# A change to a kernel

A Trainium2 kernel in raw Bass. Each change is traced through the code before it is run; then its result is given, and at the end why.

## The inputs

From the reference program:

~~~python
D_MODEL = 1024
BATCH = 1
SEQ = 1024
DEPTH = 2
QBLOCK = 128
WINDOW = 128
EPS = 1e-6
ROPE_THETA = 10000.0
MLA_HEADS = D_MODEL // 128
MLA_Q_RANK = D_MODEL // 4
MLA_KV_RANK = D_MODEL // 8
MLA_NOPE = 64
MLA_ROPE = 32
MLA_V = 64
SWA_HEADS = D_MODEL // 128
SWA_KV_HEADS = SWA_HEADS // 4
SWA_HEAD_DIM = 64
FOX_HEADS = D_MODEL // 64
FOX_HEAD_DIM = 64
FOX_WIDTH = FOX_HEADS * FOX_HEAD_DIM
FORGET_BIAS_INIT = 2.0
EVEN_WIDTH = MLA_HEADS * MLA_V + SWA_HEADS * SWA_HEAD_DIM
EVEN_SPLITS = (MLA_Q_RANK, MLA_KV_RANK, MLA_ROPE, SWA_HEADS * SWA_HEAD_DIM,
               SWA_KV_HEADS * SWA_HEAD_DIM, SWA_KV_HEADS * SWA_HEAD_DIM, EVEN_WIDTH)
ODD_SPLITS = (FOX_WIDTH, FOX_WIDTH, FOX_WIDTH, FOX_HEADS, FOX_WIDTH)
N_EVEN = (DEPTH + 1) // 2
N_ODD = DEPTH // 2
DEPTH_2 = 1
MIX_WIDTH = D_MODEL
MLSTM_WIDTH = D_MODEL // 2
MLSTM_HEADS = 4
MLSTM_HEAD_DIM = MLSTM_WIDTH // MLSTM_HEADS
CHUNK = 64
CONV_WIDTH = 4
POOL_WIDTH = MIX_WIDTH - MLSTM_WIDTH
MEM_LEN = 256
def setup_inputs(seed=0):
    out = dict(first_inputs(seed))
    for name, value in second_inputs(seed + 1).items():
        if name != "x":
            out[name + "_2"] = value
    return out
def setup_inputs(seed=0):
    import zlib
    import numpy as np
    out = dict(_drawn_inputs(seed))
    spreads = {}
    factors = {'e_g_in': 3.056,
     'e_g_q_a': 8.0,
     'e_g_kv_a': 8.0,
     'e_sinks': 36.514,
     'b_i_2': 64.0,
     'head_norm_g_2': 4.912,
     'router_bias_2': 2.912,
     'ln_moe_b_2': 2.853,
     'o_g_in': 8.0,
     'o_b_f': 5.364,
     'pool_scale_2': 3.677}
    for name, (base, spread) in spreads.items():
        noise = np.random.default_rng([zlib.crc32(name.encode()), seed]).standard_normal(out[name].shape)
        drawn = base * np.exp(spread * noise) if base else spread * noise
        out[name] = __import__('jax').numpy.asarray(drawn.astype(out[name].dtype))
    for name, factor in factors.items():
        out[name] = (out[name] * factor).astype(out[name].dtype)
    return out
~~~

## The kernel

This version passes the check below. Parts that the changes do not touch are left out, as marked.

~~~python
from contextlib import ExitStack
import concourse.bass as bass
from concourse import mybir
F32 = mybir.dt.float32
BF16 = mybir.dt.bfloat16
I32 = mybir.dt.int32
U32 = mybir.dt.uint32
ALU = mybir.AluOpType
ACT = mybir.ActivationFunctionType
AXX = mybir.AxisListType.X
MUL, ADD, SUB, MAX, MIN = ALU.mult, ALU.add, ALU.subtract, ALU.max, ALU.min
S = 1024
D = 1024
NT = 8
# ... lines 15 to 34 left out
C_TR = 752
C_EB = 880
C_TI = 896
C_N = 904
CAP = 256
LIMIT = 192
# ... lines 41 to 44 left out
    def __init__(self, sem, base=0):
        self.sem, self.base, self.n = sem, base, 0
# ... lines 47 to 60 left out
    def wait_ge(self, event, value):
        if value > self.seen.get(id(event), 0):
            self.eng.wait_ge(event.sem, event.base + value)
            self.seen[id(event)] = value
class Chain:
    def __init__(self, eng, sem):
        self.eng, self.sem, self.n = eng, sem, 0
# ... lines 68 to 70 left out
    def done(self):
        self.eng.wait_ge(self.sem, self.n)
def program(nc, x, positions, e_g_in, e_w_in, e_g_q_a, e_w_q_up, e_g_kv_a, e_w_kv_up, e_sinks, e_w_out,
# ... lines 74 to 78 left out
    with ctx:
        def event(name):
            return Event(ctx.enter_context(nc.semaphore(name)))
        vec, act, pe, pool, sync = nc.vector, nc.scalar, nc.tensor, nc.gpsimd, nc.sync
        A = ctx.enter_context(nc.sbuf_tensor("arena", [128, 52920], F32))
        PS = ctx.enter_context(nc.psum_tensor("banks", [128, 4096], F32))
        identb = ctx.enter_context(nc.sbuf_tensor("identb", [128, 128], BF16))
        maskq = ctx.enter_context(nc.sbuf_tensor("maskq", [128, 128], BF16))
        IDX = ctx.enter_context(nc.sbuf_tensor("slots", [128, 32], I32))
        PUT = ctx.enter_context(nc.sbuf_tensor("places", [128, 32], I32))
# ... lines 89 to 109 left out
        CST = area(C_N)
# ... lines 111 to 115 left out
        def bank(b, n=1):
            return PS[:, 512 * b:512 * (b + n)]
        def cols(buf, t):
            return buf[:, :, 128 * t:128 * t + 128]
        def tiled(buf, k):
            return buf.rearrange("p (k c) -> p k c", k=k)
# ... lines 122 to 127 left out
        def mm(o, a, b, start, stop):
            return pe.matmul(o, a, b, start=start, stop=stop)
# ... lines 130 to 166 left out
        V = Waits(vec)
        C = Waits(act)
        P = Waits(pe)
        G = Waits(pool)
        Y = Waits(sync)
        vs = Chain(vec, c_v.sem)
# ... lines 173 to 192 left out
        def load(dst, src, event):
            sync.dma_start(dst, src, allow_slow_non_contiguous=True).then_inc(event.sem, 16)
        def load_k(dst, src, event):
            sync.dma_start(dst, src.rearrange("(k p) c -> p k c", p=128)).then_inc(event.sem, 16)
# ... lines 197 to 247 left out
        def dve_constants():
            V.wait_ge(d_c, 16)
            vec.tensor_copy(identb[:, :], ident).then_inc(const_done.sem, 1)
            vec.tensor_copy(maskq[:, :], CST[:, C_MQ:C_MQ + 128]).then_inc(const_done.sem, 1)
# ... lines 252 to 268 left out
        def dve_angles_2():
# ... lines 270 to 282 left out
            vec.tensor_scalar(kk, kk, -3.1415925, 3.1415925, MAX, MIN).then_inc(angles_done.sem, 1)
# ... lines 284 to 292 left out
        def turn_tile(src, n, b4=4, b5=5):
            for half in range(2):
                view = bank(b4 if half == 0 else b5)
                for j in range(4):
                    k = 4 * half + j
                    m = tr(view[:, 128 * j:128 * j + 128], src[:, 128 * k:128 * k + 128])
                m.then_inc(n.sem, 1)
# ... lines 300 to 341 left out
        def act_entry():
            act_entry_squares(0)
            act_entry_squares(1)
            for i in range(NT + 2):
# ... lines 346 to 353 left out
                if i < NT:
                    C.wait_ge(x_turned, 2 * i + 1)
                    act.activation(HT[:, 0:4, 128 * i:128 * i + 128], tiled(bank(4), 4), ACT.Copy).then_inc(ht_a.sem, 1)
# ... lines 357 to 458 left out
        def act_queries():
            meet(C, entry_over)
            for i in range(NT + 1):
                if i < NT:
# ... lines 463 to 467 left out
                    act.activation(VM[:, i, :], gb, ACT.Copy, scale=0.5).then_inc(v_out.sem, 1)
                if i >= 1:
                    t = i - 1
                    C.wait_ge(q_turned, 2 * t + 1)
                    act.activation(QT8[0:96, 0:4, 128 * t:128 * t + 128], tiled(bank(4)[0:96, :], 4),
                                   ACT.Copy).then_inc(qt_a.sem, 1)
# ... lines 474 to 584 left out
        def act_pairs(st, exponentials, filler):
            for s in range(st.n + 1):
                if s < st.n:
                    exponentials(s)
                if s >= 1:
                    for dst, src in turned_out(st, C, s - 1, 0):
                        act.activation(dst, src, ACT.Copy).then_inc(pt_a.sem, 1)
                filler(s)
                if s >= 1:
                    for dst, src in turned_out(st, C, s - 1, 1):
                        act.activation(dst, src, ACT.Copy).then_inc(pt_a.sem, 1)
                    if s % 4 == 0 and st.by_act(("o", s // 4 - 1)):
                        st.turned(C, ("o", s // 4 - 1))
                        C.wait_ge(og_done, st.og + s // 4 - 1)
                        act.activation(st.GRT, bank(5), ACT.Copy).then_inc(pt_a.sem, 1)
        def dve_pairs(st, largest, gate, gate_ready, filler):
            for s in range(st.n + 2):
# ... lines 602 to 620 left out
                if 1 <= s <= st.n:
                    for h in range(2):
                        for dst, src in turned_out(st, V, s - 1, h):
                            vec.tensor_copy(dst, src).then_inc(pt_v.sem, 1)
# ... lines 625 to 631 left out
        def act_gate(src, u, free):
            C.wait_ge(gate_done, free)
            act.activation(GE[u % 2][:, 0:128], src, ACT.Tanh, scale=0.5).then_inc(f_a.sem, 1)
        def dve_gate(dst, src, u, f):
            V.wait_ge(f_a, f)
            vec.scalar_tensor_tensor(dst, GE[u % 2][:, 0:128], 1.0, src, ADD, MUL).then_inc(gate_done.sem, 1)
# ... lines 638 to 643 left out
        MLA_UNITS = [("g", 0), ("g", 1), ("k", 0), ("g", 2), ("k", 1)] + [("g", t) for t in range(3, 8)]
# ... lines 645 to 651 left out
        def pe_mla_unit(q, u):
            kind, n = MLA_UNITS[u]
# ... lines 654 to 677 left out
        def act_mla_unit(q, u):
            C.wait_ge(f_pe, mla.f + 10 * q + u + 1)
            zb = mla_bank(q, u)
            kind, n = MLA_UNITS[u]
# ... lines 682 to 692 left out
        def dve_mla_unit(q, u):
            kind, n = MLA_UNITS[u]
# ... lines 695 to 733 left out
        def dve_mla_largest(s):
            n, a8 = 128 * (s % 8 + 1), at8[s % 6]
            for h in range(2):
                V.wait_ge(s_done, mla.s + 2 * s + h + 1)
                vec.tensor_reduce(a8[:, h:h + 1], bank(2 * h, 2)[:, 0:n], AXX, MAX, negate=True).then_inc(mx_done.sem, 1)
# ... lines 739 to 771 left out
        def pe_swa_unit(unit, b, free):
            P.wait_ge(f_a, swa_fa + free)
            P.wait_ge(gate_done, swa_g + swa_gates(free))
            kind, q, j = unit
# ... lines 776 to 790 left out
        def act_swa_unit(unit, b):
            kind, q, j = unit
# ... lines 793 to 799 left out
            elif kind == "v":
                act.activation(VS[:, j, :], bank(b)[:, 0:128], ACT.Copy, scale=0.5).then_inc(f_a.sem, 1)
            elif kind == "q":
                C.wait_ge(ws_done, 8 * (q - 1))
                act.activation(QS[q % 2][:, 512 * j:512 * j + 512], bank(b), ACT.Copy, scale=0.125).then_inc(f_a.sem, 1)
            else:
                act_gate(bank(b)[:, 0:128], 8 * q + j, swa_g + 8 * q + j - 1)
        def dve_swa_unit(unit, b):
            kind, q, j = unit
# ... lines 809 to 872 left out
        def act_swa():
# ... lines 874 to 876 left out
            for s in range(32 + 3):
# ... lines 878 to 887 left out
                if 1 <= s <= 32:
# ... lines 889 to 893 left out
                    act.activation(tiled(PW[i % 8], 2)[:, :, lo:256], tiled(bank(4 + k % 2), 2)[:, :, lo:256],
                                   ACT.Copy).then_inc(sw_out.sem, 1)
                for unit in swa_steps(s)[1:]:
                    act_swa_unit(unit, swa_bank(unit))
                if s >= 6 and s % 4 == 2:
# ... lines 899 to 902 left out
                    act.activation(GRTS, bank(4 + k % 2), ACT.Copy).then_inc(sw_out.sem, 1)
# ... lines 904 to 972 left out
        def act_turned(st, t):
            C.wait_ge(x_turned, st.turn + 2 * t + 1)
            act.activation(HT[:, 0:4, 128 * t:128 * t + 128], tiled(bank(4), 4), ACT.Copy).then_inc(ht_a.sem, 1)
# ... lines 976 to 1016 left out
            def bank(self, p, i):
                return bank((7 * (p - self.first) + i) % 4)
        def pe_pair(st, p, i):
            n = p - st.first
            e = st.lefts[n % 2]
            left, right = ((st.rows(2 * p, 0), st.weight(0, 0)), (st.rows(2 * p, 1), st.weight(1, 0)), (e[1], st.right[1]),
# ... lines 1023 to 1032 left out
            if i == 2:
                P.wait_ge(st.right_v, 2)
                P.wait_ge(st.left, n + 1)
# ... lines 1036 to 1047 left out
        def pe_out_pairs(st, names, before, more=None, ahead=None):
# ... lines 1049 to 1073 left out
        def act_pair_first(st, p):
# ... lines 1075 to 1078 left out
            act.activation(st.p1, st.bank(p, 0), ACT.Copy).then_inc(st.p1_done.sem, 1)
        def act_pairs_rms(st, before, stored, made=0, ahead=None):
# ... lines 1081 to 1094 left out
        def act_pair_scale(st, t, xb):
            x_landed(C, xb, t)
            act.activation(XB[t % 3], XB[t % 3], ACT.Copy, scale=ALPHA).then_inc(st.scaled.sem, 1)
        def act_pairs_ln(st, before, xb, ahead=None, between=None):
# ... lines 1099 to 1112 left out
        def dve_pair_right(st):
            vec.tensor_tensor(st.right[0], st.weight(0, 1), st.weight(0, 0), SUB).then_inc(st.right_v.sem, 1)
            V.wait_ge(st.right_v, 1)
            vec.tensor_tensor(st.right[1], st.weight(1, 1), st.right[0], SUB).then_inc(st.right_v.sem, 1)
# ... lines 1117 to 1141 left out
        def dve_pairs_rms(st, names, before, xb, gains, made=0):
# ... lines 1143 to 1166 left out
        def pool_left_pair(st, p):
# ... lines 1168 to 1176 left out
            pool.tensor_tensor(e[2], a12, e[1], SUB).then_inc(st.left.sem, 1)
        def pool_pairs(st, names, before, xb, root_of):
# ... lines 1179 to 1183 left out
            for p in range(st.first, 4):
                n = p - st.first
                a, b = XB[2 * p % 3], XB[(2 * p + 1) % 3]
                if n == 0:
# ... lines 1188 to 1190 left out
                    pool.tensor_tensor(st.weight(0, 1), st.weight(1, 1), st.weight(0, 1), SUB).then_inc(st.right_p.sem, 1)
                for t in (2 * p, 2 * p + 1):
# ... lines 1193 to 1196 left out
                    if t == 2 * p:
                        G.wait_ge(st.p1_done, n + 1)
                        pool.tensor_tensor(a[:, 0:512], a[:, 0:512], st.p1, ADD).then_inc(st.added.sem, 1)
                        if n == 0:
                            G.wait_ge(st.right_v, 2)
                            pool.tensor_tensor(st.right[2], st.weight(1, 0), st.right[1], SUB).then_inc(st.right_p.sem, 1)
# ... lines 1203 to 1229 left out
        def act_shares(i, dst, b):
            C.wait_ge(shares_made, i + 1)
            act.activation(dst, b, ACT.Copy).then_inc(shares_out.sem, 1)
# ... lines 1233 to 1262 left out
        RIGHT = [tiled(WR[3][:, 0:2048], 4), tiled(WR[3][:, 2048:4096], 4), tiled(A[:, X0:X0 + 2048], 4)]
# ... lines 1264 to 1403 left out
        def act_fox_unit(unit):
# ... lines 1405 to 1407 left out
            act.activation((QF, KF)[j][0][:, 512 * n:512 * n + 512], fox_bank(unit), ACT.Copy,
                           scale=(0.125, 1.0)[j]).then_inc(ring_a.sem, 1)
        def pe_quad(n, j, part=0, parts=1):
# ... lines 1411 to 1413 left out
            left, right = ((w[0][0], right_part(0, 0)), (e[1], RIGHT[1]), (w[0][1], right_part(1, 0)), (e[0], RIGHT[0]),
# ... lines 1415 to 1440 left out
        def act_quad_first(n):
# ... lines 1442 to 1445 left out
            act.activation(c11, bank(6 + 7 * n % 2), ACT.Copy, scale=f).then_inc(quad_a.sem, 1)
        def act_gate_tanh(q):
            for n in range(2):
                C.wait_ge(quad_v, 14 * q + (7, 5)[n])
                C.wait_ge(gates_done, 2 * q - 1 + n)
                act.activation(GX[n], OT[:, q, 512 * n:512 * n + 512], ACT.Tanh, scale=0.5).then_inc(tanh_done.sem, 1)
# ... lines 1452 to 1472 left out
        def pool_left(n):
# ... lines 1474 to 1483 left out
            pool.tensor_tensor(e[2], w[0][1], e[1], SUB).then_inc(left_made.sem, 1)
        def pool_right():
            b11, b12, b21, b22 = right_part(0, 0), right_part(0, 1), right_part(1, 0), right_part(1, 1)
            pool.tensor_tensor(RIGHT[0], b12, b11, SUB).then_inc(right_made.sem, 1)
            G.wait_ge(right_made, 1)
            pool.tensor_tensor(RIGHT[1], b22, RIGHT[0], SUB).then_inc(right_made.sem, 1)
            stored_all(G)
            G.wait_ge(right_made, 2)
            pool.tensor_tensor(RIGHT[2], b21, RIGHT[1], SUB).then_inc(right_made.sem, 1)
            G.wait_ge(ff_proj, 2)
            fox_made(G, ("k", 0, 1))
            pool.tensor_tensor(b12, b22, b12, SUB).then_inc(right_made.sem, 1)
# ... lines 1496 to 1624 left out
        def act_fox():
# ... lines 1626 to 1634 left out
            for u in range(FOX_STEPS):
# ... lines 1636 to 1638 left out
                if u % 2:
                    C.wait_ge(vt_turned, u)
                    C.wait_ge(st_pv, u - 1)
                    act.activation(VF[:, 0:4, :], tiled(bank(4), 4), ACT.Copy).then_inc(vt_a.sem, 1)
                    C.wait_ge(vt_turned, u + 1)
                    act.activation(VF[:, 4:8, :], tiled(bank(5), 4), ACT.Copy).then_inc(vt_a.sem, 1)
# ... lines 1645 to 1721 left out
        def dve_fox():
# ... lines 1723 to 1731 left out
            vec.scalar_tensor_tensor(e, lf, -1.0, lf, MUL, MAX).then_inc(ff_biased.sem, 1)
# ... lines 1733 to 1821 left out
        class Units:
# ... lines 1823 to 1830 left out
            def bank(self, key):
                return bank(6 + self.of[key][0] % 2)
# ... lines 1833 to 1837 left out
            def emptied(self, eng, key):
                _, by, n = self.of[key]
# ... lines 1840 to 1864 left out
        PSC = stats(4)
# ... lines 1866 to 1970 left out
        def act_mix_tanh(h, w):
            C.wait_ge(conv_done, 2 * h + w + 1)
            C.wait_ge(silu_done, 2 * h + w)
            act.activation(EX, CV[h % 2][w], ACT.Tanh, scale=0.5).then_inc(conv_exp.sem, 1)
        def act_mix_qk(h, w, n):
# ... lines 1976 to 1978 left out
            act.activation(zb[:, 3 + 512 * n:515 + 512 * n], mix.bank(("qk"[w], h, n)), ACT.Copy).then_inc(f_a.sem, 1)
        def act_mix_vo(h, t):
# ... lines 1981 to 1985 left out
            act.activation(VO[h % 2][:, t, 130:258], zb[:, 128:256], ACT.Tanh, scale=0.5).then_inc(f_a.sem, 1)
# ... lines 1987 to 2075 left out
        def dve_mix_gates_1():
# ... lines 2077 to 2087 left out
            vec.scalar_tensor_tensor(EXg, LF, -1.0, LF, MUL, MAX).then_inc(gate_step.sem, 1)
# ... lines 2089 to 2122 left out
        def dve_mix_states():
            V.wait_ge(gate_act, 2)
            so_b = tiled(SO[0:4, :], 1).to_broadcast([4, 4, 8])
            vec.tensor_tensor(tiled(SO4[0:4, :], 4), so_b, tiled(CST[0:4, C_BD:C_BD + 32], 4), MUL).then_inc(gate_step.sem, 1)
# ... lines 2127 to 2184 left out
        def act_mixer():
# ... lines 2186 to 2201 left out
            for s in range(32 + 3):
# ... lines 2203 to 2206 left out
                if s >= 3:
# ... lines 2208 to 2210 left out
                    act.activation(OT[:, h, 128 * t:128 * t + 128], bank(4)[:, 0:128], ACT.Copy).then_inc(hn_out.sem, 1)
# ... lines 2212 to 2313 left out
        def act_pools(s):
            for piece in POOLS.get(s, ()):
                if piece[0] == "u":
# ... lines 2317 to 2322 left out
                    act.activation(UP[1 - g % 2][:, 512 * n:512 * n + 512], mix.bank(piece), ACT.Copy).then_inc(f_a.sem, 1)
                else:
                    g = piece[1]
                    C.wait_ge(z_done, 24)
                    for n in range(2):
                        mix.made(C, ("pm", g, n))
                        act.activation(OT[:, 4 + g, 512 * n:512 * n + 512], mix.bank(("pm", g, n)), ACT.Identity,
                                       scale=PSC[:, g:g + 1]).then_inc(f_a.sem, 1)
        def dve_pools(s):
            for piece in POOLS.get(s - 1, ()):
                g = piece[1]
                if piece[0] == "u" and piece[2] == 1:
# ... lines 2335 to 2349 left out
                    vec.scalar_tensor_tensor(UM[g % 2][:, 16:1024], cur[:, 16:1024], 1.0 / win, u[:, 16:1024], MUL,
                                             SUB).then_inc(pool_in.sem, 1)
# ... lines 2352 to 2381 left out
        def dve_pairs_ln(st, names, before, gains, stored, per=16):
# ... lines 2383 to 2450 left out
        XR = [tiled(scr(40, 2048), 4), tiled(scr(48, 2048), 4), tiled(A[:, X0:X0 + 2048], 4)]
# ... lines 2452 to 2463 left out
        def pe_cross_quad(n):
            landed(P, f"cross {n // 2}")
            e = XL[n % 2]
            for i in range(7):
                left, right = ((cross_columns(n, 0, 0), cross_rows(0, 0)), (cross_columns(n, 0, 1), cross_rows(1, 0)), (e[1], XR[1]),
# ... lines 2469 to 2484 left out
        def act_cross_quad(n):
            C.wait_ge(qx_made, 7 * n + 1)
            act.activation(cross_places(n)[0], bank(7 * n % 4), ACT.Copy, scale=1.0 / 16.0).then_inc(qx_first.sem, 1)
# ... lines 2488 to 2507 left out
        def pool_cross():
# ... lines 2509 to 2511 left out
            pool.tensor_tensor(XR[0], cross_rows(0, 1), cross_rows(0, 0), SUB).then_inc(qx_right.sem, 1)
            G.wait_ge(qx_right, 1)
            pool.tensor_tensor(XR[1], cross_rows(1, 1), XR[0], SUB).then_inc(qx_right.sem, 1)
            G.wait_ge(qx_right, 2)
            pool.tensor_tensor(XR[2], cross_rows(1, 0), XR[1], SUB).then_inc(qx_right.sem, 1)
            pool.tensor_tensor(cross_rows(0, 1), cross_rows(1, 1), cross_rows(0, 1), SUB).then_inc(qx_right.sem, 1)
            for n in range(4):
# ... lines 2519 to 2524 left out
                gs(pool.tensor_tensor(e[1], e[0], a11, SUB))
                gs(pool.tensor_tensor(a21, a11, a21, SUB))
                gs.done()
                pool.tensor_tensor(e[2], a12, e[1], SUB).then_inc(qx_left.sem, 1)
# ... lines 2529 to 2546 left out
        def pe_cross_ahead():
# ... lines 2548 to 2550 left out
            for t in range(2):
                P.wait_ge(mem_a, 2 * t)
                turn_tile(MEM[:, t, :], mem_turned)
# ... lines 2554 to 2556 left out
        def pe_cross():
# ... lines 2558 to 2574 left out
            for s in range(NT + 2):
# ... lines 2576 to 2585 left out
                if 1 <= s <= NT:
# ... lines 2587 to 2590 left out
                    turn_tile(PX[t % 2], px_turned)
# ... lines 2592 to 2605 left out
        def act_cross_values(g, c):
            if c % 2 == 0:
                C.wait_ge(xv_done, 8 * g + c + 1)
                act.activation(OT[:, c, 512 * g:512 * g + 512], bank(6), ACT.Copy).then_inc(ox_a.sem, 1)
# ... lines 2610 to 2613 left out
        def act_cross_ahead():
            for t in range(2):
                for half in range(2):
                    C.wait_ge(mem_turned, 2 * t + half + 1)
                    act.activation(MT[:, 4 * half:4 * half + 4, 128 * t:128 * t + 128], tiled(bank(4 + half), 4),
                                   ACT.Copy).then_inc(mem_a.sem, 1)
        def act_cross():
            meet(C, out3_over)
            for j in range(2):
                for c in range(4):
                    xu.made(C, ("k", j, c))
                    act.activation(KX[:, 4 * j + c, :], xu.bank(("k", j, c))[:, 0:256], ACT.Copy).then_inc(f_a.sem, 1)
            for n in range(4):
                act_cross_quad(n)
            for s in range(NT + 2):
                for c in CROSS_VALUES.get(s, ())[:2]:
                    act_cross_values(*c)
                if 1 <= s <= NT:
                    t = s - 1
                    C.wait_ge(px_turned, 2 * t + 1)
                    act.activation(HT[:, 0:4, 128 * t:128 * t + 128], tiled(bank(4), 4), ACT.Copy).then_inc(px_a.sem, 1)
# ... lines 2635 to 2644 left out
        def dve_cross():
# ... lines 2646 to 2654 left out
            for s in range(NT + 2):
                if s < NT:
                    V.wait_ge(xs_done, s + 1)
                    vec.tensor_reduce(ent8[s % 3][:, 0:4], tiled(bank(2 * (s % 2), 2), 4), AXX, MAX,
# ... lines 2659 to 2686 left out
        IO = scr(0.5625, 128)
# ... lines 2688 to 2696 left out
        def sp_out4():
# ... lines 2698 to 2709 left out
            load(IO, cst[:, C_N:C_N + 128], d_r)
# ... lines 2711 to 2734 left out
        def rt(n):
            r_at[0] += n
            assert r_at[0] <= 24 * KW
            return SCR[:, r_at[0] - n:r_at[0]]
        SCO, SEL_, GWt, CH = rt(128), rt(128), rt(128), rt(128)
        M1, N1, M2, N2, TT = [rt(32) for _ in range(5)]
# ... lines 2741 to 2755 stand in the diff
        def act_route():
# ... lines 2757 to 2777 stand in the diff
            vs.done()
            vs(vec.reciprocal(SCO, SCO))
            vs.done()
            vs(vec.tensor_tensor(v3(SEL_, 16), v3(SCO, 16), tiled(RBs, 1).to_broadcast([128, 8, 16]), ADD))
            vs.done()
            sv = v3(SEL_, 4)
            def lane(a, i):
                return v3(a, 4)[:, :, i]
            vs(vec.tensor_tensor(M1, sv[:, :, 0], sv[:, :, 1], MAX))
            vs(vec.tensor_tensor(N1, sv[:, :, 0], sv[:, :, 1], MIN))
            vs(vec.tensor_tensor(M2, sv[:, :, 2], sv[:, :, 3], MAX))
            vs(vec.tensor_tensor(N2, sv[:, :, 2], sv[:, :, 3], MIN))
            vs.done()
            vs(vec.tensor_tensor(TT, M1, M2, MIN))
            vs(vec.tensor_tensor(N1, N1, N2, MAX))
            vs(vec.tensor_tensor(M1, M1, M2, MAX))
            vs.done()
            vs(vec.tensor_tensor(TT, TT, N1, MAX))
# ... lines 2796 to 2798 left out
            vs(vec.tensor_reduce(GM, v3(TT, 4), AXX, MAX))
            vs.done()
            vs(vec.tensor_tensor(v3(EQ, 4), v3(TT, 4), v3(GM, 1).to_broadcast([128, 8, 4]), ALU.is_equal))
            vs(vec.tensor_tensor(v3(NE, 4), v3(TT, 4), v3(GM, 1).to_broadcast([128, 8, 4]), ALU.is_lt))
            b4 = BT.rearrange("p (g i j) -> p g i j", i=4, j=3)
            s4 = SEL_.rearrange("p (g i) -> p g i", i=4)
            for i in range(3):
                n = 3 - i
                one = s4[:, :, i:i + 1].to_broadcast([128, 32, n])
                vs(vec.tensor_tensor(b4[:, :, i + 1:4, i], one, s4[:, :, i + 1:4], ALU.is_ge))
                vs(vec.tensor_tensor(b4[:, :, i, i:3], s4[:, :, i + 1:4], one, ALU.is_gt))
            vs.done()
            vs(vec.tensor_tensor(FR[:, 0:8], lane(NE, 0), lane(NE, 1), MUL))
            vs(vec.tensor_copy(lane(IGr, 0), lane(EQ, 0)))
            vs(vec.tensor_tensor(lane(IGr, 1), lane(EQ, 1), lane(NE, 0), MUL))
            vs.done()
            vs(vec.tensor_reduce(RK, BT.rearrange("p (g j) -> p g j", j=3), AXX, ADD))
            vs(vec.tensor_tensor(lane(IGr, 2), lane(EQ, 2), FR[:, 0:8], MUL))
            vs(vec.tensor_tensor(FR[:, 8:16], FR[:, 0:8], lane(NE, 2), MUL))
# ... lines 2818 to 2855 stand in the diff
            vs.done()
            vs(vec.tensor_reduce(D12[:, 0:8], v3(FAR, 16), AXX, MIN))
            vs(vec.tensor_reduce(D12[:, 8:16], v3(TMP, 16), AXX, MAX))
            vs.done()
            vs(vec.tensor_scalar(COL, D12, 1.0 / 128.0, -0.49609375, MUL, ADD))
            vs.done()
            vs(vec.tensor_scalar(COL, COL, MAGIC, None, ADD))
# ... lines 2863 to 2884 stand in the diff
            vs.done()
            vs(vec.reciprocal(GM, GM))
            vs.done()
            vs(vec.tensor_scalar(GM, GM, 1.0 / ALPHA, None, MUL))
            vs.done()
            vs(vec.tensor_tensor(v3(GWt, 16), v3(GWt, 16), v3(GM, 1).to_broadcast([128, 8, 16]), MUL))
            for i_ in range(2):
                vs(vec.tensor_tensor(v3((TMP, FAR)[i_], 16), v3(SLOT, 16),
                                     v3(D12[:, 8 * i_:8 * i_ + 8], 1).to_broadcast([128, 8, 16]), ALU.is_equal))
            vs.done()
            for i_ in range(2):
                vs(vec.tensor_tensor((TMP, FAR)[i_], (TMP, FAR)[i_], GWt, MUL))
            vs.done()
            for i_ in range(2):
# ... lines 2899 to 2909 stand in the diff
        YS = [scr(48, 1024), scr(52, 1024), scr(20, 1024)]
        OTf = [OT[:, k, :] for k in range(8)]
        XG = OTf[0:4]
        XT = [tiled(A[:, 12288 + 2048 * i:12288 + 2048 * i + 8 * NS], 8) for i in range(2)]
        d_xg = [event(f"rows_landed_{i}") for i in range(4)]
        d_put = event("rows_added_to_tokens")
        xg_turned, xt_a, xt_v = event("rows_turned"), event("rows_out_by_act"), event("rows_out_by_dve")
# ... lines 2917 to 2925 left out
        def gather(j):
            c = block_of(j)
            G.wait_ge(xg_turned, 2 * (j - 3))
            pool.indirect_dma_start(out=XG[j % 4], out_offset=None, in_=x4,
                                    in_offset=bass.IndirectOffsetOnAxis(ap=IDX[:, c:c + 1].bitcast(U32), axis=0)
                                    ).then_inc(d_xg[j % 4].sem, 16)
        def pool_moe():
# ... lines 2933 to 2935 left out
            G.wait_ge(r_index, 2)
            for j in range(4):
                gather(j)
            for y in range(8):
                for j in range(3 * y + 4, min(3 * y + 7, 24)):
                    gather(j)
                for i in range(3 * y, 3 * y + 3):
# ... lines 2943 to 2946 left out
                    pool.indirect_dma_start(out=x5, out_offset=bass.IndirectOffsetOnAxis(
                        ap=PUT[:, c:c + 1].bitcast(U32), axis=0), in_=YS[i % 3], in_offset=None,
                        compute_op=ADD).then_inc(d_put.sem, 16)
        def sp_moe():
# ... lines 2951 to 2955 left out
            for x in range(1, 16):
                Y.wait_ge(gu_done, x)
                if x + 3 < 16:
                    load_expert(x + 3)
                if x + 1 < 16:
                    Y.wait_ge(dn_done, 3 * ((x - 1) // 2 + 1))
# ... lines 2962 to 2970 stand in the diff
            P.wait_ge(d_d[x % 2], 16 * (x // 2 + 1))
            P.wait_ge(ys_a, i - 1)
            P.wait_ge(ys_v, i - 1)
            for n in range(2):
# ... lines 2975 to 2980 stand in the diff
                P.wait_ge(ys_a, i - 1)
                P.wait_ge(ys_v, i - 1)
                for n in range(2):
                    for k in range(2):
                        for side in range(2):
                            m = mm(bank((2, 6)[i % 2] + n)[64 * side:64 * side + 64, :],
# ... lines 2987 to 2989 left out
        def pe_moe():
            meet(P, out4_over)
            P.wait_ge(r_exp, 1)
            P.wait_ge(r_index, 2)
            for j in range(2):
                pe_moe_turn(j)
            for x in range(17):
                y = x // 2
                if x < 16:
                    landed(P, f"expert {x}")
                    P.wait_ge(xt_a, 3 * y + 2 + x % 2)
                    P.wait_ge(xt_v, 3 * y + 2 + x % 2)
# ... lines 3002 to 3008 left out
                    m.then_inc(gu_done.sem, 1)
                if x == 0:
                    pe_slot_gates()
                    P.wait_ge(gs_done, 1)
                if x < 15:
# ... lines 3014 to 3021 stand in the diff
                eng.wait_ge(gu_done, 2 * y)
                for side in range(2):
                    m = copy(XT[side][:, k0:k0 + 4, 128:192], tiled(src, 4)[:, :, 64 * side:64 * side + 64])
            else:
                x = 2 * y + j % 3 // 2
                eng.wait_ge(gu_done, x - 1)
                m = copy(XT[x % 2][:, k0:k0 + 4, 0:128], tiled(src, 4))
# ... lines 3029 to 3035 stand in the diff
        def moe_downs(x):
            y = (x - 1) // 2
            return [] if x < 1 else [3 * y + 1, 3 * y + 2] if (x - 1) % 2 else [3 * y]
        def act_moe():
            meet(C, out4_over)
            C.wait_ge(r_index, 2)
            for j in range(2):
                act_moe_turned(j)
            for x in range(17):
                if x < 16:
# ... lines 3046 to 3052 stand in the diff
                    C.wait_ge(dn_done, i + 1)
                    C.wait_ge(gs_done, 1)
# ... lines 3055 to 3065 stand in the diff
                dve_moe_turned(j)
            dve_slot_gates()
            for x in range(17):
                if x < 16:
                    ge = GEX[x % 2]
                    V.wait_ge(ge_exp, x + 1)
                    vs(vec.scalar_tensor_tensor(ge, ge, 1.0, bank(0)[:, 0:2 * NS], ADD, MUL))
                    vs.done()
# ... lines 3074 to 3088 stand in the diff
        fb_z, fb_h, fb_t, fb_tc, fb_y, fb_add, fb_x = (
            e.again() for e in (proj_done, ht_done, xg_turned, xt_a, dn_done, res_done, ge_exp))
        fb_end, fb_st, fb_step, fb_x4 = event("all_summed"), event("all_stored"), event("all_step"), event("all_tokens_landed")
        vf = Chain(vec, fb_step.sem)
        gw3 = v3(GWt, 16)
        HS = [scr(40 + 2 * i, 512) for i in range(2)]
        HF = [scr(44 + 2 * i, 256) for i in range(2)]
        def sp_all():
            Y.wait_ge(d_put, 384)
            Y.wait_ge(xg_turned, 48)
# ... lines 3099 to 3136 left out
        def act_all():
            for i in range(128):
                C.wait_ge(fb_z, i + 1)
                C.wait_ge(fb_t, i - 1)
                act.activation(HS[i % 2][:, 256:512], bank(6 + i % 2)[:, 0:256], ACT.Exp, scale=-1.0).then_inc(fb_x.sem, 1)
                C.wait_ge(fb_t, i + 1)
                C.wait_ge(fb_y, i - 1)
                act.activation(HF[i % 2], bank(4 + i % 2)[:, 0:256], ACT.Copy).then_inc(fb_tc.sem, 1)
        def dve_all():
# ... lines 3146 to 3162 left out
            vec.memset(GSL, 0.0).then_inc(fb_end.sem, 1)
# ... lines 3164 to 3170 left out
        def sp_last():
            Y.wait_ge(d_put, 384)
            Y.wait_ge(xg_turned, 48)
# ... lines 3174 to 3185 left out
        def act_last():
            for t in range(NT):
                s = lnst[t % 3]
                C.wait_ge(mean_scaled, t + 1)
                act.activation(OTf[t], OTf[t], ACT.Identity, scale=s[:, 15:16], bias=s[:, 16:17]).then_inc(last_norm.sem, 1)
# ... lines 3191 to 3298 left out
def constants():
# ... lines 3300 to 3312 left out
    c[:, C_TR:C_TR + 128] = q[:, None] < q[None, :]
    c[:, C_EB:C_EB + 16] = CAP * np.arange(16)
    c[:, C_TI:C_TI + 8] = q[:, None] + 128 * np.arange(8)[None, :]
# ... lines 3316 to 3318 left out
def kernel(**inputs):
# ... lines 3320 to 3325 left out
    for name in _INS:
        a = _np.ascontiguousarray(inputs[name])
        arrays[f"in_{name}_dram"] = a
        args.append(nc.dram_tensor(f"in_{name}_dram", a.shape, _mybir.dt.from_np(a.dtype), kind="ExternalInput").ap())
    a = constants()
    arrays["in_tables_dram"] = a
    args.append(nc.dram_tensor("in_tables_dram", a.shape, _mybir.dt.from_np(a.dtype), kind="ExternalInput").ap())
    args.append(nc.dram_tensor("out_0_dram", (1, S, D), F32, kind="ExternalOutput").ap())
# ... lines 3334 to 3336 left out
~~~

## The check

Each version is built for the chip and then run in the instruction-level simulator with its race detector on. The run must end, and the outputs must be finite and agree with the reference within bounds. A version can fail by a data race, a semaphore race, a deadlock, NaN or inf, wrong values, a read of memory that it has not written, or a refusal by the build. The simulator fills memory that was never written with NaN and refuses most reads of bytes that still belong to an earlier tile.

## Change 1, to the kernel above

~~~diff
--- before.py
+++ after.py
@@ -2741,15 +2741,19 @@
         GM = rt(8)
         EQ, NE, IGr, FR = rt(32), rt(32), rt(32), rt(16)
         BT, RK = rt(384), rt(128)
-        ONE = rt(128)
-        PRE, POS = rt(144), rt(128)
-        SLOT, TMP, FAR = rt(128), rt(128), rt(128)
+        PRE = rt(16)
+        SLOT, TMP, FAR, OVER = rt(128), rt(128), rt(128), rt(128)
         SIDE, KIND = rt(16), rt(32)
         D12, COL, LO, G12, MXC = rt(16), rt(16), rt(16), rt(16), rt(1)
-        TOK, GSL = rt(8), rt(32)
-        ROW, BLK = rt(2048), rt(512)
+        GSL, WHO = rt(32), rt(32)
+        HIC, G_REST, SLOT_LOW = rt(16), rt(16), rt(32)
+        def rb(n):
+            return rt(n // 2).bitcast(BF16)
+        ONE, CHB, ORD = rb(128), rb(128), rb(128)
+        ROW, BLK, WHERE, GATE3 = rb(2048), rb(512), rb(1024), rb(1536)
         r_exp, r_chosen, r_counted, r_row, r_idx, r_index = (
             event("router_exp"), event("chosen"), event("counted"), event("slot_row"), event("slots_counted"), event("slots_known"))
+        r_lo, r_masks = event("slot_places"), event("route_constants")
         flag_done, r_grow, r_gs, gs_done = event("flag_known"), event("slot_gate_row"), event("slot_gates_summed"), event("slot_gates_known")
         def v3(a, c):
             return a.rearrange("p (t c) -> p t c", c=c)
@@ -2757,21 +2761,43 @@
             act_shares(5, RS[1], bank(7))
             C.wait_ge(r_done, NT)
             act.activation(SCO, bank(6)[:, 0:128], ACT.Exp, scale=-1.0).then_inc(r_exp.sem, 1)
+            C.wait_ge(r_lo, 1)
+            act.activation(tiled(WHERE, 16)[:, :, 32:64], tiled(BLK, 16), ACT.Identity,
+                           scale=CST[:, C_TI:C_TI + 1]).then_inc(r_lo.sem, 1)
         def pe_route_slots():
+            P.wait_ge(r_masks, 1)
             P.wait_ge(r_chosen, 1)
-            mm(bank(7)[:, 0:128], CST[:, C_TR:C_TR + 128], CH, True, True)
-            mm(bank(7)[:, 128:256], ONE, CH, True, True).then_inc(r_counted.sem, 1)
+            mm(bank(7)[:, 0:128], ORD, CHB, True, False)
+            for t in range(1, NT):
+                m = mm(bank(7)[:, 16 * t:128], ONE, CHB[:, 0:128 - 16 * t], False, t == NT - 1)
+            m.then_inc(r_counted.sem, 1)
+            mm(bank(7)[:, 128:256], ONE, CHB, True, True).then_inc(r_counted.sem, 1)
+            P.wait_ge(r_lo, 3)
             for j in range(16):
-                P.wait_ge(r_row, j + 1)
-                m = mm(bank(6)[:, 0:32], ROW[:, 128 * j:128 * j + 128], BLK[:, 32 * j:32 * j + 32], j == 0, j == 15)
+                P.wait_ge(r_row, j // 4 + 1)
+                m = mm(bank(6)[:, 0:64], ROW[:, 128 * j:128 * j + 128], WHERE[:, 64 * j:64 * j + 64], j == 0, j == 15)
             m.then_inc(r_idx.sem, 1)
         def pe_slot_gates():
             P.wait_ge(r_index, 2)
+            P.wait_ge(r_grow, 3)
             for j in range(16):
-                P.wait_ge(r_grow, j + 1)
-                m = mm(bank(6)[:, 0:32], ROW[:, 128 * j:128 * j + 128], BLK[:, 32 * j:32 * j + 32], j == 0, j == 15)
+                m = mm(bank(6)[:, 0:96], ROW[:, 128 * j:128 * j + 128], GATE3[:, 96 * j:96 * j + 96], j == 0, j == 15)
             m.then_inc(r_gs.sem, 1)
         def dve_route():
+            vs(vec.memset(ONE, 1.0))
+            vs(vec.tensor_copy(ORD, CST[:, C_TR:C_TR + 128]))
+            vs(vec.memset(SIDE, 0.0))
+            vs.done()
+            vs(vec.memset(SIDE.rearrange("p (a s c) -> p a s c", a=2, s=2)[:, :, 1, :], 64.0 - 4 * CAP))
+            vs(vec.tensor_copy(KIND, CST[:, C_TI:C_TI + 1].to_broadcast([128, 32])))
+            for i_ in range(2):
+                vs(vec.tensor_scalar(HIC[:, 8 * i_:8 * i_ + 8], CST[:, C_TI:C_TI + 8], CST[:, C_TI:C_TI + 1], -float(S),
+                                     SUB, ADD))
+            vs.done()
+            kind = KIND.rearrange("p (a s c b) -> p a s c b", a=2, s=2, b=2)
+            vs(vec.tensor_scalar(kind[:, :, 1, :, 0], kind[:, :, 1, :, 0], 128.0, None, ADD))
+            vec.tensor_scalar(kind[:, :, :, :, 1], kind[:, :, :, :, 1], 256.0, None, ADD).then_inc(r_masks.sem, 1)
+            V.wait_ge(r_masks, 1)
             V.wait_ge(r_exp, 1)
             V.wait_ge(d_r, 48)
             vs(vec.tensor_scalar(SCO, SCO, 1.0, None, ADD))
@@ -2818,38 +2844,22 @@
             vs.done()
             vs(vec.tensor_tensor(lane(IGr, 3), lane(EQ, 3), FR[:, 8:16], MUL))
             vs.done()
-            vs(vec.memset(ONE, 1.0))
-            vec.scalar_tensor_tensor(v3(CH, 4), v3(RK, 4), 1.5, v3(IGr, 1).to_broadcast([128, 32, 4]), ALU.is_lt,
+            vec.scalar_tensor_tensor(v3(CHB, 4), v3(RK, 4), 1.5, v3(IGr, 1).to_broadcast([128, 32, 4]), ALU.is_lt,
                                      MUL).then_inc(r_chosen.sem, 1)
-            vs(vec.memset(PRE[:, 0:16], 0.0))
-            vs(vec.memset(SIDE, 0.0))
-            vs.done()
-            vs(vec.memset(SIDE.rearrange("p (a s c) -> p a s c", a=2, s=2)[:, :, 1, :], 64.0 - 4 * CAP))
-            vs(vec.tensor_copy(KIND, CST[:, C_TI:C_TI + 1].to_broadcast([128, 32])))
-            vs.done()
-            kind = KIND.rearrange("p (a s c b) -> p a s c b", a=2, s=2, b=2)
-            vs(vec.tensor_scalar(kind[:, :, 1, :, 0], kind[:, :, 1, :, 0], 128.0, None, ADD))
-            vs(vec.tensor_scalar(kind[:, :, :, :, 1], kind[:, :, :, :, 1], 256.0, None, ADD))
             V.wait_ge(r_chosen, 1)
+            vs(vec.tensor_copy(CH, CHB))
+            vs(vec.tensor_scalar(FAR, CHB, -65536.0, 65536.0, MUL, ADD))
             V.wait_ge(r_counted, 1)
-            cb = bank(7)
-            for t in range(NT):
-                vs.done()
-                vs(vec.tensor_tensor(PRE[:, 16 * t + 16:16 * t + 32], PRE[:, 16 * t:16 * t + 16], cb[:, 128 + 16 * t:144 + 16 * t], ADD))
-            vs.done()
-            vs(vec.tensor_tensor(POS, PRE[:, 0:128], cb[:, 0:128], ADD))
-            vs.done()
+            POS = bank(7)[:, 0:128]
             eb = tiled(CST[:, C_EB:C_EB + 16], 1).to_broadcast([128, 8, 16])
             vs(vec.tensor_tensor(v3(SLOT, 16), v3(POS, 16), eb, ADD))
-            for t in range(NT):
-                vs(vec.scalar_tensor_tensor(TMP[:, 16 * t:16 * t + 16], POS[:, 16 * t:16 * t + 16], 127.5, SIDE, ALU.is_gt, MUL))
-            vs.done()
-            vs(vec.tensor_scalar(POS, POS, LIMIT - 0.5, 65536.0, ALU.is_gt, MUL))
-            vs(vec.tensor_scalar(FAR, CH, -65536.0, 65536.0, MUL, ADD))
+            vs(vec.scalar_tensor_tensor(v3(TMP, 16), v3(POS, 16), 127.5, tiled(SIDE, 1).to_broadcast([128, 8, 16]), ALU.is_gt,
+                                        MUL))
+            vs(vec.tensor_scalar(OVER, POS, LIMIT - 0.5, 65536.0, ALU.is_gt, MUL))
             vs.done()
             vs(vec.tensor_tensor(SLOT, SLOT, TMP, ADD))
             vs.done()
-            vs(vec.tensor_tensor(SLOT, SLOT, POS, ADD))
+            vs(vec.tensor_tensor(SLOT, SLOT, OVER, ADD))
             vs.done()
             vs(vec.tensor_tensor(FAR, FAR, SLOT, ADD))
             vs(vec.tensor_tensor(TMP, SLOT, CH, MUL))
@@ -2863,22 +2873,32 @@
             vs.done()
             vs(vec.tensor_scalar(COL, COL, MAGIC, None, SUB))
             vs.done()
+            vec.tensor_tensor(v3(BLK, 32), tiled(IO[:, 0:32], 1).to_broadcast([128, 16, 32]),
+                              v3(COL, 1).to_broadcast([128, 16, 32]), ALU.is_equal).then_inc(r_lo.sem, 1)
             vs(vec.scalar_tensor_tensor(LO, COL, -128.0, D12, MUL, ADD))
-            vs(vec.tensor_tensor(v3(BLK, 32), tiled(IO[:, 0:32], 1).to_broadcast([128, 16, 32]),
-                                 v3(COL, 1).to_broadcast([128, 16, 32]), ALU.is_equal))
-            vs.done()
-            vs(vec.tensor_scalar(TOK, CST[:, C_TI:C_TI + 8], -float(S), None, ADD))
-            vs.done()
-            for j in range(16):
-                vec.tensor_scalar(ROW[:, 128 * j:128 * j + 128], IO, LO[:, j:j + 1], TOK[:, j % 8:j % 8 + 1],
-                                  ALU.is_equal, MUL).then_inc(r_row.sem, 1)
+            vs.done()
+            for i_ in range(4):
+                vec.tensor_tensor(v3(ROW[:, 512 * i_:512 * i_ + 512], 128), tiled(IO, 1).to_broadcast([128, 4, 128]),
+                                  v3(LO[:, 4 * i_:4 * i_ + 4], 1).to_broadcast([128, 4, 128]),
+                                  ALU.is_equal).then_inc(r_row.sem, 1)
+                if i_ == 0:
+                    V.wait_ge(r_lo, 1)
+                    vec.tensor_tensor(tiled(WHERE, 16)[:, :, 0:32], tiled(BLK, 16),
+                                      v3(HIC, 1).to_broadcast([128, 16, 32]), MUL).then_inc(r_lo.sem, 1)
             V.wait_ge(r_idx, 1)
-            vec.tensor_scalar(IDX[:, :], bank(6)[:, 0:32], float(S), float(S - 1), ADD, MIN).then_inc(r_index.sem, 1)
-            vs(vec.scalar_tensor_tensor(GSL, bank(6)[:, 0:32], 0.0, KIND, ALU.is_ge, MUL))
-            vs.done()
-            vec.scalar_tensor_tensor(PUT[:, :], bank(6)[:, 0:32], float(S), GSL, ADD, ADD).then_inc(r_index.sem, 1)
+            vs(vec.tensor_copy(SLOT_LOW, bank(6)[:, 32:64]))
+            vs.done()
+            vs(vec.tensor_tensor(WHO, bank(6)[:, 0:32], SLOT_LOW, ADD))
+            vs.done()
+            vec.tensor_scalar(IDX[:, :], WHO, float(S), float(S - 1), ADD, MIN).then_inc(r_index.sem, 1)
+            vs(vec.scalar_tensor_tensor(GSL, WHO, 0.0, KIND, ALU.is_ge, MUL))
+            vs.done()
+            vec.scalar_tensor_tensor(PUT[:, :], WHO, float(S), GSL, ADD, ADD).then_inc(r_index.sem, 1)
             vs(vec.tensor_tensor(GWt, SCO, CH, MUL))
-            vs(vec.tensor_reduce(MXC, PRE[:, 128:144], AXX, MAX))
+            V.wait_ge(r_counted, 2)
+            vs(vec.tensor_reduce(PRE, bank(7)[:, 128:256].rearrange("p (t c) -> p c t", c=16), AXX, ADD))
+            vs.done()
+            vs(vec.tensor_reduce(MXC, PRE, AXX, MAX))
             vs.done()
             vec.tensor_scalar(FLG[:, :], MXC, float(LIMIT), None, ALU.is_gt).then_inc(flag_done.sem, 1)
             vs(vec.tensor_reduce(GM, v3(GWt, 16), AXX, ADD))
@@ -2899,11 +2919,19 @@
                 vs(vec.tensor_reduce(G12[:, 8 * i_:8 * i_ + 8], v3((TMP, FAR)[i_], 16), AXX, ADD))
             vs.done()
         def dve_slot_gates():
-            for j in range(16):
-                vec.tensor_scalar(ROW[:, 128 * j:128 * j + 128], IO, LO[:, j:j + 1], G12[:, j:j + 1], ALU.is_equal,
-                                  MUL).then_inc(r_grow.sem, 1)
+            parts = [rb(16) for _ in range(3)]
+            left = G12
+            for i_ in range(3):
+                vs(vec.tensor_copy(parts[i_], left))
+                vs.done()
+                if i_ < 2:
+                    vs(vec.tensor_tensor(G_REST, left, parts[i_], SUB))
+                    vs.done()
+                    left = G_REST
+                vec.tensor_tensor(v3(GATE3, 96)[:, :, 32 * i_:32 * i_ + 32], tiled(BLK, 16),
+                                  v3(parts[i_], 1).to_broadcast([128, 16, 32]), MUL).then_inc(r_grow.sem, 1)
             V.wait_ge(r_gs, 1)
-            vec.tensor_copy(GSL, bank(6)[:, 0:32]).then_inc(gs_done.sem, 1)
+            vec.tensor_reduce(GSL, bank(6)[:, 0:96].rearrange("p (i c) -> p c i", c=32), AXX, ADD).then_inc(gs_done.sem, 1)
             V.wait_ge(gs_done, 1)
         GEX = [scr(40, 2 * NS), scr(41.5, 2 * NS)]
         HTs = [scr(43 + 1.5 * i, 2 * NS) for i in range(3)]
@@ -2962,9 +2990,12 @@
                     load_down(x + 1)
         def pe_moe_turn(j):
             P.wait_ge(d_xg[j % 4], 16 * (j // 4 + 1))
-            P.wait_ge(xt_a, j)
-            P.wait_ge(xt_v, j)
-            turn_tile(XG[j % 4], xg_turned)
+            if j != 1:
+                P.wait_ge(xt_a, j)
+                P.wait_ge(xt_v, j)
+            turn_tile(XG[j % 4], xg_turned, turned_bank(j), turned_bank(j) + 1)
+        def turned_bank(j):
+            return 2 if j == 1 else 4
         def pe_moe_down(x):
             wd, i = tiled(WD[x % 2], 2), 3 * (x // 2) + x % 2
             P.wait_ge(ht_done, x + 1)
@@ -2975,6 +3006,8 @@
                 for k in range(2):
                     m = mm(bank((2, 6)[i % 2] + n), HTs[x % 3][:, NS * k:NS * k + 128], wd[:, k, 512 * n:512 * n + 512],
                            k == 0, k == 1)
+                if n == 0 and x % 2 == 0 and x < 14:
+                    pe_moe_turn(3 * (x // 2) + 4)
             m.then_inc(dn_done.sem, 1)
             if x % 2:
                 i += 1
@@ -3014,8 +3047,6 @@
                     pe_moe_turn(3 * y + 2 + x % 2)
                 if x >= 1:
                     pe_moe_down(x - 1)
-                if x % 2 and x < 15:
-                    pe_moe_turn(3 * y + 4)
         def moe_turned(eng, copy, j, k0, src, done):
             y = j // 3
             if j % 3 == 1:
@@ -3029,7 +3060,7 @@
             m.then_inc(done.sem, 1)
         def act_moe_turned(j):
             C.wait_ge(xg_turned, 2 * j + 1)
-            moe_turned(C, lambda dst, src: act.activation(dst, src, ACT.Copy), j, 0, bank(4), xt_a)
+            moe_turned(C, lambda dst, src: act.activation(dst, src, ACT.Copy), j, 0, bank(turned_bank(j)), xt_a)
         def moe_turns(x):
             y = x // 2
             return [j for j in ((3 * y + 3, 3 * y + 4) if x % 2 else (3 * y + 2,)) if j < 24]
@@ -3046,7 +3077,7 @@
                     C.wait_ge(gu_half, x + 1)
                     C.wait_ge(ht_done, x - 1)
                     act.activation(GEX[x % 2], bank(0)[:, 0:2 * NS], ACT.Tanh, scale=0.5).then_inc(ge_exp.sem, 1)
-                for j in moe_turns(x)[:1]:
+                for j in moe_turns(x):
                     act_moe_turned(j)
                 for i in moe_downs(x):
                     c = column(i)
@@ -3055,11 +3086,9 @@
                     C.wait_ge(d_put, 48 * ((i - 3) // 3 + 1))
                     act.activation(YS[i % 3][:, 0:512], bank((2, 6)[i % 2]), ACT.Identity,
                                    scale=GSL[:, c:c + 1]).then_inc(ys_a.sem, 1)
-                for j in moe_turns(x)[1:]:
-                    act_moe_turned(j)
         def dve_moe_turned(j):
             V.wait_ge(xg_turned, 2 * j + 2)
-            moe_turned(V, vec.tensor_copy, j, 4, bank(5), xt_v)
+            moe_turned(V, vec.tensor_copy, j, 4, bank(turned_bank(j) + 1), xt_v)
         def dve_moe():
             meet(V, out4_over)
             for j in range(2):
@@ -3074,15 +3103,13 @@
                     V.wait_ge(gu_done, x + 1)
                     V.wait_ge(dn_done, 3 * ((x - 3) // 2 + 1))
                     vec.scalar_tensor_tensor(HTs[x % 3], ge, 0.5, bank(1)[:, 0:2 * NS], MUL, MUL).then_inc(ht_done.sem, 1)
-                for j in moe_turns(x)[:1]:
+                for j in moe_turns(x):
                     dve_moe_turned(j)
                 for i in moe_downs(x):
                     c = column(i)
                     V.wait_ge(dn_done, i + 1)
                     V.wait_ge(d_put, 48 * ((i - 3) // 3 + 1))
                     vec.tensor_scalar(YS[i % 3][:, 512:1024], bank((3, 7)[i % 2]), GSL[:, c:c + 1], None, MUL).then_inc(ys_v.sem, 1)
-                for j in moe_turns(x)[1:]:
-                    dve_moe_turned(j)
         fb_w = [d.again() for d in d_w[0:2]]
         for d_, n_ in ((xg_turned, 48), (xt_a, 24), (ht_done, 16), (dn_done, 24), (ge_exp, 16)):
             d_.block(n_)
~~~

### Trace

1. The hunks in order.
 - Allocation: ONE, CHB, ORD, ROW, BLK, WHERE and GATE3 become bf16 views. PRE shrinks to 16, and OVER, WHO, HIC, G_REST, SLOT_LOW, r_lo and r_masks are new.
 - `act_route` gains an activation into WHERE[..., 32:64].
 - `pe_route_slots` accumulates prefix counts in bank 7 columns 0:128 with eight matmuls. Totals go to bank 7 columns 128:256, and each part has its own `r_counted` increment. The index product goes to bank 6 columns 0:64.
 - `pe_slot_gates` multiplies ROW with GATE3 into bank 6 columns 0:96.
 - `dve_route` builds its constants early, reads POS directly in bank 7, writes WHERE[..., 0:32], and sums two index parts.
 - `dve_slot_gates` splits G12 into three bf16 parts.
 - The MoE part sends turn 1 to banks 2 and 3, and turn 3y+4 runs inside down(x). ACT and DVE take both turns before the downs.

2. Space. `scr(43 + 1.5 * i, 2 * NS)` with 384 columns gives KW = 256, so the assertion allows 6144 words. From SCO on:
 - 672 up to TT, then GM to RK give 1304, PRE 1320, four of 128 give 1832, SIDE and KIND 1880, and D12 to MXC 1945.
 - GSL and WHO give 2009, HIC, G_REST and SLOT_LOW 2073, the three small bf16 areas 2265, the large ones (1024+256+512+768) 4825, and the parts 4849.
 The old total was 4801. The start of `r_at` is left out, but the growth is 48 words. If the tail met YS[2] at word 5120, only the last `parts` would be there, and they are dead before `gs_done`, for which ACT waits.

3. Are the prefix counts right? For t=1, `bank(7)[:, 16:128]` adds CHB tiles 0..6. For t=4, columns 64:128 add tiles 0..3. For t=7, columns 112:128 add tile 0. Tile t' thus receives tiles 0..t'-1, plus ORD for earlier rows of its own tile. Only the first matmul has start, so the later ones add where bits are set. The 0/1 operands are exact in bf16. The positions match the old PRE plus local count.

4. Are index values exact in bf16? HIC = (C_TI[t] - C_TI[0]) - 1024 = 128t - 1024, from -1024 to -128, all exact. The low part is BLK times p with p at most 127, also exact. Their sum is token - 1024, negative for a filled slot and 0 for an empty one, as `is_ge` 0 and the +1024 expect. WHERE block j holds 64 columns, 0:32 high and 32:64 low, and `SLOT_LOW` copies 32:64. The copy keeps each instruction to one PSUM input.

5. Can `r_lo` be met by the wrong increments? BLK's write raises it to 1. ACT waits for 1 and adds 1. DVE waits for 1 after ROW block 0 and adds 1. PE waits for 3, which is all of them. No other increment can be first. ROW quarters: j=0 waits `r_row` 1, j=7 waits 2, j=15 waits 4; four increments exist. Both counts agree.

6. `r_masks`. ONE and ORD are written before a `vs.done()`, SIDE and KIND before the next, and the last `kind` update signals. PE waits for 1. Those constants are now written before `V.wait_ge(r_exp, 1)`. Who last held those words, and where `dve_route` is called, are in left-out lines, so this stays undecided.

7. Bank 7 handover. PE issues:
 `m.then_inc(r_counted.sem, 1)` on the t=7 matmul, then
 `mm(bank(7)[:, 128:256], ONE, CHB, True, True).then_inc(r_counted.sem, 1)` with no wait between them. DVE does `V.wait_ge(r_counted, 1)`, sets `POS = bank(7)[:, 0:128]`, and at once runs `vec.tensor_tensor(v3(SLOT, 16), v3(POS, 16), eb, ADD)`, then two more reads of POS. Is the totals matmul ordered before those reads? The value 1 arrives when t=7 completes, and the totals matmul completes only at value 2. `V.wait_ge(r_counted, 2)` stands much later, after the PUT write.

8. Do disjoint columns excuse it? The bank is the same (512 fp32 wide, both column ranges inside it), and so are all four quadrants, since both cover 128 partitions. The Trainium skill's PSUM page says TensorE writing and VectorE reading one bank and quadrant at once is a collision even at disjoint columns, and that guarding must go by bank, not address. The old code signalled `r_counted` only after the second matmul, so value 1 covered both. The new order removes that cover. Nothing PE waits for sits between the two increments, and DVE waits for nothing that follows the totals matmul. The pair is unordered.

9. Could the start flag of the totals matmul spoil POS? It clears bits, not data, and nothing accumulates there later. Values survive apart from the collision.

10. Gates. Part 0 is bf16(G12), G_REST = G12 - part 0, and parts 1 and 2 follow, with `vs.done()` after each producer. `r_grow` reaches 3, the value PE awaits. GATE3 has 16 blocks of 96, and `"p (i c) -> p c i"` with c=32 sums the three parts. PE's earlier `r_index` 2 covers DVE's reads of bank 6. The gates keep near fp32 precision.

11. MoE turns. Turn 1 uses banks 2 and 3 without `xt` waits. Outer x=0 waits `xt_a` and `xt_v` 2, before the first down (i=0, at x=1) writes bank 2. Turn 2 in banks 4 and 5 waits for 2, which includes turn 0's evacuation.

12. Deadlock through turn 3y+4? At outer x=1, down(0) runs n=0, then turn 4, then n=1. Turn 4 needs gather 4 (issued before any scatter) and `xt` 4, whose turn 3 ACT and DVE take first. They then take turn 4, needing `gu_done` 2, posted before down(0), and only then wait `dn_done` 1. At outer x=7 (y=3), turn 13 needs gather 13, behind scatters 0..8, whose YS tiles come from outer x=6 or earlier. At outer x=13, turn 22 is the last inner one; down(14) has none and `moe_turns(15)` is empty. No cycle appears.

13. Weighing: arithmetic, counts and MoE order hold on the printed lines. The early constant writes are undecided. The firm fault is step 7: bank 7 is written by PE while DVE may read it on the strength of `r_counted` 1. The forecast is a PSUM bank conflict reported as a data race. The residual doubt is whether disjoint columns of one bank are reported.

Verdict before the run: it fails with a data race (chance of passing: 27 in 100).

### Result

The version failed with a data race.

~~~text
PsumBankConflict: PSUM bank conflict (core 0): DVE READ(banks) and the earlier PE WRITE(banks) both use PSUM bank 7, partitions 0-31, and nothing orders them: the earlier instruction is PE instruction #4858 and engine DVE is only synchronized with PE instructions through #4857.
Prior Instruction I-6933 :  PE Matmult out=[dt.float32@banks_set+3712:[[4096, 128], [1, 128]]] in=[dt.bfloat16@arena_set+76530:[[105840, 128], [1, 128]], dt.bfloat16@arena_set+76402:[[105840, 128], [1, 128]]] start_tensor_calc=True stop_tensor_calc=True tile_size=(128, 128) tile_position=(0, 0)  update:S[counted]++1
Current Instruction I-15400 : DVE TensorTensor wait:S[counted]>=1 out=[dt.float32@arena_set+37448:[[52920, 128], [1, 128]]] in=[dt.float32@banks_set+3584:[[4096, 128], [1, 128]], dt.float32@arena_set+52080:[[52920, 128], [0, 8], [1, 16]]] op=AluOpType.add  update:S[vector_step]++1
~~~

## Trying a fix

Step 7 found this fault: PE #4858 writes banks_set+3712, the totals columns of bank 7, and DVE, satisfied by `S[counted]>=1`, reads POS at 3584 knowing only #4857. Its first bank 7 read must await both increments; a wait of 2 keeps the matmuls and their layout unchanged.

~~~diff
--- before.py
+++ after.py
@@ -2850,5 +2850,5 @@
             vs(vec.tensor_copy(CH, CHB))
             vs(vec.tensor_scalar(FAR, CHB, -65536.0, 65536.0, MUL, ADD))
-            V.wait_ge(r_counted, 1)
+            V.wait_ge(r_counted, 2)
             POS = bank(7)[:, 0:128]
             eb = tiled(CST[:, C_EB:C_EB + 16], 1).to_broadcast([128, 8, 16])
~~~

Value 2 arrives only with the totals matmul, so all three POS reads follow every printed PE write to bank 7 in the route. The later wait for 2 becomes redundant, which `Waits` drops. PE posts both increments before it needs anything that DVE does after this wait, so no deadlock follows. The remaining risk lies in the index, gate and MoE parts, which the stop may have hidden, and in likely overlaps of the grown scratch space. Chance of passing: 82 in 100.

The patched version passed the check.

The pass confirms that the race is gone and shows that no other fault trips this check; the patched version was not run on a chip. The wait for 2 cures the fault without excess order. It gives up the overlap of the three POS reads with the totals matmul, so the first increment and the later wait serve no separate purpose. On "must await both increments": one increment, on the totals matmul alone, would also do.

## Why change 1 failed

The deciding rule stands in the Trainium skill's PSUM page: two engines are kept apart by bank and quadrant, not by address. Before the change, the only `r_counted` increment sat on the second matmul, after which PE wrote nothing more to bank 7 in `pe_route_slots`.

On a chip the POS reads would be harmed where the accesses overlap. The page measured the collision for a TensorE write against a VectorE read at disjoint columns, with status 1004 and colliding readers mostly getting wrong data. This kernel was not run on a chip.

The trace in hindsight. The trace's forecast was right. Steps 7 and 8 decided it, and both hold. The recount agrees: 4849 words against 4801, nine bank 7 matmuls, `r_lo` reaching 3, `r_row` 4, `r_grow` 3.

Step 2's remark that only `parts` could meet YS[2] rests on the left-out start of `r_at`, and step 6 leaves the earlier owner of the constants' words open for the same kind of reason.

The first result settles step 13's doubt: disjoint columns of one bank are reported. The patched version keeps the early constants and the allocation, so neither trips the simulator.

To carry over. When a change splits one completion signal into two, list every instruction the old value covered, and check that each other-engine access ordered only after the first value shares no PSUM bank and quadrant with a matmul that only the second value covers, even at disjoint columns.
